# A change to a kernel

A Trainium2 kernel in raw Bass. Each change is traced through the code before it is run; then its result is given, and at the end why.

## The inputs

From the reference program:

~~~python
D_MODEL = 1024
BATCH = 1
SEQ = 512
DEPTH = 2
HEAD_DIM = 64
A_HEADS = 6
A_PAIRS = ((128, 1), (512, 4), (2048, 16))
B_HEADS = 4
B_QK_DIM = 32
B_V_DIM = 2 * B_QK_DIM
C_HEADS = 6
C_Q_LORA = 256
C_KV_LORA = 128
C_NOPE = 64
C_ROPE = 32
C_V = 64
ROPE_THETA = 10000.0
MIX_WIDTH = (A_HEADS + B_HEADS + C_HEADS) * HEAD_DIM
A_COLS = 3 * A_HEADS * HEAD_DIM
B_COLS = B_HEADS * (2 * 2 * B_QK_DIM + B_V_DIM)
C_COLS = C_Q_LORA + C_KV_LORA + C_ROPE
IN_COLS = A_COLS + B_COLS + C_COLS
NUM_BUCKETS = 32
MAX_DISTANCE = 2048
BIAS_HEADS = A_HEADS + B_HEADS
FF_DIM = -(-8 * D_MODEL // (3 * 256)) * 256
Q_BLOCK = 128
DEEPNORM_ALPHA = (2 * DEPTH) ** 0.25
DEEPNORM_BETA = (8 * DEPTH) ** -0.25
LN_EPS = 1e-5
LATENT_EPS = 1e-6
SUBLN_EPS = 1e-5
DEPTH_2 = 1
GRID_W = 64
CTX_LEN = 256
RET_HEADS = 4
RET_QK_DIM = 256
RET_V_DIM = 512
RET_CHUNK = 128
CONV_DIM = D_MODEL
CONV_WIDTH = 31
D_FF = 2816
ROPE_BASE = 10000.0
EPS = 1e-6
N_MOD = 9
RET_QK_W = RET_HEADS * RET_QK_DIM
def setup_inputs(seed=0):
    out = dict(first_inputs(seed))
    for name, value in second_inputs(seed + 1).items():
        if name != "x":
            out[name + "_2"] = value
    return out
def setup_inputs(seed=0):
    import zlib
    import numpy as np
    out = dict(_drawn_inputs(seed))
    spreads = {}
    factors = {'q_norm_g': 6.09, 'kv_norm_g': 3.589}
    for name, (base, spread) in spreads.items():
        noise = np.random.default_rng([zlib.crc32(name.encode()), seed]).standard_normal(out[name].shape)
        drawn = base * np.exp(spread * noise) if base else spread * noise
        out[name] = __import__('jax').numpy.asarray(drawn.astype(out[name].dtype))
    for name, factor in factors.items():
        out[name] = (out[name] * factor).astype(out[name].dtype)
    return out
~~~

## The kernel

This version passes the check below. Parts that the changes do not touch are left out, as marked.

~~~python
import math
from contextlib import ExitStack
import numpy as np
import concourse.bass as bass
from concourse import mybir
F32 = mybir.dt.float32
F32R = mybir.dt.float32r
ALU = mybir.AluOpType
ACT = mybir.ActivationFunctionType
ADD, SUB, MUL, MAX, MIN = ALU.add, ALU.subtract, ALU.mult, ALU.max, ALU.min
D = 1024
S = 512
# ... lines 13 to 17 left out
SEVEN = {"f0": 3, "f1": 3, "f2": 3, "f3": 3}
# ... lines 19 to 32 left out
def weight_plan():
# ... lines 34 to 46 left out
        t = cols(1152, 4)
        for i in range(2):
            panel(("qkB", l, i), "w_in", l, range(8), t[2 * i:2 * i + 2])
        panel(("vB", l), "w_in", l, range(8), cols(1664, 2))
        t = cols(0, 6)
        for i in range(3):
            panel(("qkA", l, i), "w_in", l, range(8), t[2 * i:2 * i + 2])
        for i in range(2):
            panel(("vA", l, i), "w_in", l, range(4 * i, 4 * i + 4), cols(768, 3))
        kr = list(range(2304, 2336))
        panel(("ckv", l), "w_in", l, range(8), cols(2176, 1) + [[-1] * 64 + kr + kr[16:] + kr[:16]])
        panel(("cq", l), "w_in", l, range(8), cols(1920, 2))
        uq = []
        for h in range(0, 6, 2):
            two = [list(range(96 * i, 96 * i + 96)) for i in (h, h + 1)]
            uq.append([c for own in two for c in own[:64]])
            uq.append([c for own in two for c in own[64:] + own[80:] + own[64:80]])
        kn = []
        for h in range(0, 6, 2):
            kn.append(list(range(128 * h, 128 * h + 64)) + list(range(128 * h + 128, 128 * h + 192)))
        vn = []
        for h in range(0, 6, 2):
            vn.append(list(range(128 * h + 64, 128 * h + 128)) + list(range(128 * h + 192, 128 * h + 256)))
        panel(("uk", l), "w_ukv", l, range(1), kn)
        panel(("uv", l), "w_ukv", l, range(1), vn)
        panel(("uq", l), "w_uq", l, range(2), uq)
        for f, n in ((0, 3), (3, 3), (6, 2)):
            panel(("woAB", l, f), "w_o", l, range(5), cols(128 * f, n))
        for f in (0, 4):
            panel(("woC", l, f), "w_o", l, range(5, 8), cols(128 * f, 4))
        ffn("f%d" % l, "w_gate", "w_up", "w_down", l, 0, 0)
    ffn("f2", "w_ffn1_in_2", "w_ffn1_in_2", "w_ffn1_out_2", 0, 0, FF)
    for h in range(HEADS):
        panel(("q", h), "w_in_2", 0, range(8), cols(256 * h, 2))
        panel(("k", h), "w_in_2", 0, range(8), cols(1024 + 256 * h, 2))
        for i in range(2):
            panel(("v", h, i), "w_in_2", 0, range(4 * i, 4 * i + 4), cols(2048 + 512 * h, 4))
        panel(("cv", 2 * h), "w_in_2", 0, range(8), [cols(6144 + 256 * h, 1)[0], cols(7168 + 256 * h, 1)[0]])
        for i in range(2):
            panel(("rg", h, i), "w_in_2", 0, range(8), cols(4096 + 512 * h + 256 * i, 2))
        panel(("cv", 2 * h + 1), "w_in_2", 0, range(8), [cols(6272 + 256 * h, 1)[0], cols(7296 + 256 * h, 1)[0]])
        for i in range(2):
            panel(("ro", h, i), "w_ret_out_2", 0, range(4 * h, 4 * h + 4), cols(512 * i, 4))
    for f in range(0, 8, 2):
        panel(("ga", f), "w_in_2", 0, range(8), cols(8192 + 128 * f, 2))
    for f in range(0, 8, 2):
        panel(("gb", f), "w_in_2", 0, range(8), cols(9216 + 128 * f, 2))
    for f in range(0, 8, 2):
        panel(("co", f), "w_conv_out_2", 0, range(8), cols(128 * f, 2))
    for f in range(0, 8, 2):
        panel(("wout", f), "w_out_2", 0, range(8), cols(128 * f, 2))
    ffn("f3", "w_ffn2_in_2", "w_ffn2_in_2", "w_ffn2_out_2", 0, 0, FF)
    at = 0
    for p in plan:
        p["blocks"] = len(p["ks"]) * len(p["tiles"])
        assert p["blocks"] <= 16
        p["at"] = at
        at += p["blocks"] * 128 * 128
    return plan, at
def lay_weights(inputs):
    plan, size = weight_plan()
    out = np.zeros(size, np.float32)
    for p in plan:
        srcs = p["src"] if isinstance(p["src"], tuple) else (p["src"],) * len(p["tiles"])
        view = out[p["at"]:p["at"] + p["blocks"] * 16384].reshape(128, len(p["ks"]), len(p["tiles"]), 128)
        k0, nk = p["ks"][0], len(p["ks"])
        for t, (src, cs) in enumerate(zip(srcs, p["tiles"])):
            w = inputs[src][p["layer"]][128 * k0:128 * (k0 + nk)]
            pad = sum(c < 0 for c in cs)
            if isinstance(cs, range):
                part = w[:, cs[0]:cs[-1] + 1]
            else:
                part = w[:, np.asarray(cs[pad:])]
            part = part.reshape(nk, 128, 128 - pad).transpose(1, 0, 2)
            if p["quarters"]:
                quarters = out[p["at"]:p["at"] + p["blocks"] * 16384].reshape(128, 4, 4, 128)
                quarters[:, 2 * t], quarters[:, 2 * t + 1] = part[:, 4:8], part[:, 0:4]
            else:
                view[:, :, t, pad:] = part
    return out
# ... lines 127 to 133 stand in the diff
    large = 16 + (np.log(df / np.float32(16)) / np.float32(math.log(128)) * np.float32(16)).astype(np.int32)
    bucket = np.where(d < 16, np.maximum(d, 0), np.minimum(large, 31))
    hot = np.zeros((34, 640), np.float32)
    for i in range(640):
        if d[i] >= 0:
            hot[bucket[i], i] = -1.0
        else:
            hot[32, i] = NEG
        c = int(0 <= d[i] <= 128) + int(d[i] >= 0 and d[i] % 4 == 0) + int(d[i] >= 0 and d[i] % 16 == 0)
        if d[i] >= 0:
            hot[33, i] = -math.log(c) if c else NEG
    rows = np.zeros((2, 10), np.float32)
    rows[0, :] = 1.0
    rows[1, :6] = 1.0
    p = np.arange(128)[:, None]
    caus = np.where(np.arange(128)[None, :] <= p, 0.0, NEG).astype(np.float32)
    caus = np.concatenate([np.zeros((128, 384), np.float32), caus], axis=1)
    inv = np.float32(10000.0) ** (-np.arange(16, dtype=np.float32) / np.float32(16))
    ang = np.arange(S, dtype=np.float32)[None, :] * inv[:, None].astype(np.float32)
    c, s = np.cos(ang), np.sin(ang)
    c, s = np.concatenate([c, c]), np.concatenate([-s, s])
    rope = np.stack([np.concatenate([c, s, c, s]), np.concatenate([s, s, s, s])], axis=1).astype(np.float32)
    inv2 = np.float32(10000.0) ** (-np.arange(0, 128, 2, dtype=np.float32) / np.float32(128))
    parts = []
    for n in (8, 64):
        ang = np.arange(n, dtype=np.float32)[None, :] * inv2[:, None]
        c, s = np.cos(ang), np.sin(ang)
        parts += [np.concatenate([c, c]), np.concatenate([-s, s])]
    rope2 = np.concatenate(parts, axis=1).astype(np.float32)
    xt = (np.arange(896)[None, :] - 384 - p).astype(np.float32)
    return {"mats": mats, "hot": hot, "rows": rows, "caus": caus, "rope": rope, "rope2": rope2, "xt": xt}
WO_TILES = ((0, ((0, 1, 2),)), (3, ((0,), (1,), (2,))), (6, ((0,), (1,))))
def attention_order():
    order = []
    heads_done = set()
    def put(*piece):
        order.append(piece)
    def tile(*name):
        for k in range(0, 8, 2):
            put(*name, k, k + 2)
            if k < 6:
                yield
    def first_kind():
        for n in range(3):
            put("prep", "qkA", n)
            for i in range(2):
                yield from tile("qkA mm", n, i)
                yield
                put("qkA out", n, i)
                yield
        for i in range(2):
            put("prep", "vA", i)
            for s in range(4):
                put("vA mm", i, s)
                yield
                put("vA out", i, s)
                yield
    def third_kind():
        put("prep", "ckv")
        yield from tile("ckv mm", 0)
        yield
        put("ckv out")
        yield
        for k, beside in enumerate((None, "latent", "latent mid", "latent out")):
            put("ckv mm", 1, 2 * k, 2 * k + 2)
            if beside:
                put(beside, "kv")
            yield
        put("k turned")
        put("prep", "cq")
        for i in range(2):
            for k in range(0, 8, 2):
                put("cq mm", i, k, k + 2)
                if (i, k) == (0, 2):
                    put("k rope")
                elif (i, k) in ((0, 4), (0, 6), (1, 0)):
                    put("kr copy", k // 2 - 2 if i == 0 else 2)
                yield
            put("cq out", i)
            yield
# ... lines 214 to 312 left out
def gate_turns(name, g, js, tags):
    if name == "f2" and g == 0:
        return [(0, 0, "c"), (1, 1, "c"), (0, 0, "x"), (1, 1, "x"), (2, 2, "c"), (2, 2, "x")] + [(j, j, "b") for j in js[3:]]
    if name == "f2":
        return [(jj, j, "b") for jj, j in enumerate(js)]
    return [(jj, j, t) for jj, j in enumerate(js) for t in tags]
def down_turns(name, g, tags):
    if name == "f2" and g == 3:
        return [(0, "x"), (0, "c"), (2, "x"), (2, "c"), (4, "x"), (6, "x"), (4, "c"), (6, "c")]
    return [(f, t) for f in range(0, 8, 2) for t in tags]
def first_turn(name, g, f, tag):
    return tag == ("c" if (name, g, f) == ("f2", 3, 6) else "x")
# ... lines 325 to 355 left out
        self.ap, self.before, self.full, self.free = ap, before, Event(), Event()
class Cell:
    def __init__(self, ap):
        self.ap, self.at, self.held, self.use = ap, 0, None, Use(ap, None)
        self.use.free = None
class Ring:
    def __init__(self, cells, uses, clock):
        self.cells, self.uses, self.clock = cells, uses, clock
    def take(self, *key):
        if key not in self.uses:
            c = min((c for c in self.cells if c.held is None), key=lambda c: c.at)
            self.clock[0] += 1
            c.at = self.clock[0]
            c.use = self.uses[key] = Use(c.ap, c.use.free)
        return self.uses[key]
    def hold(self, *key):
        if key not in self.uses:
            use = self.take(*key)
            next(c for c in self.cells if c.use is use).held = key
        return self.uses[key]
    def give(self, *key):
        for c in self.cells:
            if c.held == key:
                self.clock[0] += 1
                c.at, c.held = self.clock[0], None
    def of(self, *key):
        return self.uses.get(key) or Use(self.cells[0].ap, None)
class Pair:
    def __init__(self, name, parts, n):
        self.name, self.parts, self.n = name, parts, n
    def hi(self, k, lo=0, hi=None):
        return self.parts[0][:, k, lo:self.n if hi is None else hi]
    def lo(self, k, lo=0, hi=None):
        return self.parts[1][:, k, lo:self.n if hi is None else hi]
    def at(self, k, lo=0, hi=None):
        return self.hi(k, lo, hi), self.lo(k, lo, hi)
def raw(ap):
    return ap.bitcast(F32)
def build(nc, a, out):
    plan, _ = weight_plan()
    base = (nc.sbuf_base + 63) // 64 * 64
    KB = 1024
    ctx = ExitStack()
    with ctx:
        def sb(name, shape, kb, dt=F32):
            return nc.alloc_sbuf_tensor_at(name, shape, dt, offset=base + int(kb * KB))
        counts = []
        def count(name, step=1):
            counts.append(Count(ctx.enter_context(nc.semaphore(name)), step))
            return counts[-1]
        table = {}
        def ev(*key):
            if key not in table:
                table[key] = Event()
            return table[key]
        product = count("product")
        act_out, act_whi = count("act_out"), count("act_whi")
        dve_out, dve_wlo = count("dve_out"), count("dve_wlo")
        pool_out, pool_wlo = count("pool_out"), count("pool_wlo")
        w_landed = [count(f"w_landed{i}", 16) for i in range(2)]
        m_landed = [count(f"m_landed{i}", 16) for i in range(3)]
        w0_landed = [count(f"w0_landed{i}", 16) for i in range(4)]
        x_landed = [count(f"x_landed{i}", 16) for i in range(4)]
        k_landed = [count(f"k_landed{i}", 16) for i in range(9)]
        table_moved, ctx_landed, x_spilled, x_back = (count(n, 16) for n in ("table_moved", "ctx_landed", "x_spilled", "x_back"))
        ret_landed, cv_back, out_stored = (count(n, 16) for n in ("ret_landed", "cv_back", "out_stored"))
        cv_stored = [count(f"cv_stored{i}", 16) for i in range(2)]
        uses, clock = {}, [0]
        ps = ctx.enter_context(nc.psum_tensor("ps", [128, 4096], F32))
        banks = [Cell(ps[:, 512 * i:512 * i + 512]) for i in range(8)]
        PB, OB, AB, CB, ZB = (Ring(x, uses, clock) for x in (banks[:4], banks[4:], banks[:7], banks[2:7], banks[7:]))
        def pin(i, *key):
            if key not in uses:
                c = banks[i]
                clock[0] += 1
                c.at = clock[0]
                c.use = uses[key] = Use(c.ap, c.use.free)
            return uses[key]
        wraw = [sb(f"wraw{i}", [128, 2048], 8 * i) for i in range(2)]
        whi2, wlo2 = sb("whi", [128, 2, 2048], 16, F32R), sb("wlo", [128, 2, 2048], 32, F32R)
# ... lines 436 to 443 stand in the diff
        T0 = R + 22
        def v(name, i=0, n=1):
            return vec[:, VOFF[name] + i:VOFF[name] + i + n]
        sm_at = [0]
        def sm(n=1):
            sm_at[0] += n
            assert sm_at[0] <= 416
            return small[:, sm_at[0] - n:sm_at[0]]
        TB = sb("TB", [128, 11, 512], R)
        hot, hrow = sb("hot", [34, 640], T0 + 44), sb("hrow", [34, 10], T0 + 46.75)
        rope = sb("rope", [128, 2, 512], T0 + 79)
        cc = sm(16)
        dl = sb("dl", [128, DEPTH, 4, 32], T0 + 47)
        eps5, eps6 = sm(), sm()
        lam = [(sb(f"pr{l}", [128, 2, 32], T0 + 48 + 0.25 * l), sm(2), sm(2), sm(), sm(), sm()) for l in range(DEPTH)]
        csil = sm(16)
        csv = csil.rearrange("p (k n) -> p k n", n=2)
        MOD = sm(144)
        grow = sb("grow", [10, 640], T0 + 49)
        MW = [sb(f"MW{i}", [128, 2048], T0 + (28, 36, 63)[i]) for i in range(3)]
        c32 = sb("c32", [128, 8, 32], T0 + 60)
        mrow = [sb(f"mrow{i}", [128, 256], T0 + 61 + i) for i in range(2)]
        LATE_MODS = (34, 35)
        MWl = [sb(f"MWl{i}", [128, 2048], R + 56 + 8 * i) for i in range(2)]
        c32l = sb("c32l", [128, 8, 32], R + 72)
        mrowl = [sb(f"mrowl{i}", [128, 256], R + 80 + i) for i in range(2)]
        def mod_panel(m):
            return MWl[m % 2] if m in LATE_MODS else MW[m % 3]
        def mod_row(ms):
            return mrowl[0] if ms[0] in LATE_MODS else mrow[mod_groups.index(ms) % 2]
        QA, KA = sb("QA", [128, 3, 512], T0), sb("KA", [128, 3, 512], T0 + 6)
        VA = sb("VA", [128, 4, 384], T0 + 12)
        QB, KBt = sb("QB", [128, 2, 512], T0 + 18), sb("KBt", [128, 2, 512], T0 + 22)
        VB = sb("VB", [128, 4, 256], T0 + 26)
        QN, QR = sb("QN", [128, 3, 512], T0 + 18), sb("QR", [128, 3, 512], T0 + 24)
        KN = sb("KN", [128, 3, 512], 74)
        VC = sb("VC", [128, 3, 4, 128], 90)
        LQ = (sb("LQh", [128, 2, 512], T0 + 30, F32R), sb("LQl", [128, 2, 512], T0 + 34, F32R))
        LK = (sb("LKh", [128, 1, 512], T0 + 38, F32R), sb("LKl", [128, 1, 512], T0 + 40, F32R))
        KR = sb("KR", [128, 512], T0 + 42)
        PP = sb("PP", [128, 4, 512], T0 + 44)
        PT = sb("PT", [128, 2, 13, 128], T0 + 52)
        HB, SBS, SBR = sb("HB", [128, 2, 512], T0 + 65), sb("SBS", [128, 512], T0 + 69), sb("SBR", [128, 512], T0 + 75)
        LRK, LRQ = sb("LRK", [128, 512], T0 + 40), sb("LRQ", [128, 2, 512], T0 + 34)
        HID = (sb("HIDh", [128, 6, 512], T0, F32R), sb("HIDl", [128, 6, 512], T0 + 12, F32R))
        SIL = sb("SIL", [128, 2, 512], T0 + 24)
        nm, le, rl = sm(24), sm(24), sm(24)
        HC = sb("HC", [128, 8, 256], R)
        SQL = sb("SQL", [128, 8, 512], T0)
        HIDX = (sb("HIDXh", [128, 6, 768], R + 82, F32R), sb("HIDXl", [128, 6, 768], R + 100, F32R))
        HIDM = (sb("HIDMh", [128, 6, 512], R + 24, F32R), sb("HIDMl", [128, 6, 512], R + 36, F32R))
        UC1 = (sb("UC1h", [128, 8, 256], R + 66, F32R), sb("UC1l", [128, 8, 256], R + 74, F32R))
        SIL2, CACC = sb("SIL2", [128, 2, 512], R + 82), sb("CACC", [128, 256], R + 62)
        MODv = MOD.rearrange("p (i c w) -> p i c w", c=8, w=2)
        m1, m1c, m2, m2c, m3, g1, g1c, g3 = (sm(8) for _ in range(8))
        la, lb, lc, ld_, lg, nlg, b256, b512 = (sm(8) for _ in range(8))
        vmean = sm(6)
        TM = sb("tmp_m", [128, 4, 512], R + 32)
        TA, TC, TD = sb("tmp_a", [128, 4, 512], T0 + 71), sb("tmp_c", [128, 4, 512], 56), sb("tmp_d", [128, 4, 512], R)
        UC = (sb("UCh", [128, 8, 256], R + 8, F32R), sb("UCl", [128, 8, 256], R + 16, F32R))
        O_ = sb("O_", [128, 4, 512], 48)
        DT, DC = sb("DT", [128, 896], R), sb("DC", [128, 640], R + 3.5)
        YR = sb("YR", [128, 8, 512], R + 24)
        YIN, CA = sb("YIN", [128, 2, 542], R + 40), sb("CA", [128, 2, 512], R + 44.25)
        Q4 = R + 48.25
        Qr = (sb("Qh", [128, 2, 512], Q4, F32R), sb("Ql", [128, 2, 512], Q4 + 4, F32R))
        Kr = (sb("Kh", [128, 2, 512], Q4 + 8, F32R), sb("Kl", [128, 2, 512], Q4 + 12, F32R))
        Kx = (sb("Kxh", [128, 2, 256], Q4 + 16, F32R), sb("Kxl", [128, 2, 256], Q4 + 18, F32R))
        Vr = (sb("Vh", [128, 4, 512], Q4 + 20, F32R), sb("Vl", [128, 4, 512], Q4 + 28, F32R))
        Vx = (sb("Vxh", [128, 2, 512], Q4 + 36, F32R), sb("Vxl", [128, 2, 512], Q4 + 40, F32R))
        Pr = [(sb(f"Prh{i}", [128, 1, 512], Q4 + 44 + 4 * i, F32R), sb(f"Prl{i}", [128, 1, 512], Q4 + 46 + 4 * i, F32R))
              for i in range(2)]
        Gr = (sb("Gh", [128, 4, 512], Q4, F32R), sb("Gl", [128, 4, 512], Q4 + 8, F32R))
        XT, RP = sb("XT", [128, 896], R + 100.25), sb("RP", [128, 144], R + 103.75)
        SGB, CV = sb("SGB", [128, 8, 512], R + 40), sb("CV", [128, 8, 512], R + 72)
        YO = (sb("YOh", [128, 8, 512], R + 56, F32R), sb("YOl", [128, 8, 512], R + 88, F32R))
        T3 = (sb("T3h", [128, 8, 512], R + 48, F32R), sb("T3l", [128, 8, 512], R + 8, F32R))
        W3 = sb("W3", [128, 8, 512], R + 8)
        def token_sums(hi, lo, whole):
            return [None] + list(zip(hi, lo, whole))
        def quarters_of(t, n=256):
            return [t[:, k:k + 4, at:at + n] for k, at in ((0, 0), (4, n), (0, n), (4, 0))]
        def tiles_at(name, kb, dt=F32R):
            return [sb(f"{name}{i}", [128, 4, 256], x, dt)[:, :, :] for i, x in enumerate(kb)]
        apart_kb = sb("apart_kb", [128, 2, 6656], R + 20, F32R)[:, :, 0:512].rearrange("p a (b c) -> p a b c", c=256)
        lo1, lo0 = (range(101, 117, 4), range(66, 82, 4))
        W2, T2l = (sb(n, [128, 8, 768], R + 8, dt) for n, dt in (("W2", F32), ("T2l", F32R)))
        T2h = [sb(f"T2h{i}", [128, 4, 384], R + x, F32R)[:, :, :] for i, x in enumerate((32, 38, 66, 72))]
        B22 = (sb("B22h", [128, 4, 384], R + 44, F32R), sb("B22l", [128, 4, 384], R + 50, F32R))
        tokens_of = {"f2": token_sums(T2h, quarters_of(T2l, 384), quarters_of(W2, 384)),
                     "f0": token_sums(tiles_at("t0h", [R + 105, R + 109, R + 113, R + 93]), *(tiles_at(n, [R + x for x in lo0], dt)
                                                                                               for n, dt in (("t0l", F32R), ("t0w", F32)))),
                     "f1": token_sums(tiles_at("t1h", [R + 8, R + 12, R + 16]) + [apart_kb], *(tiles_at(n, [R + x for x in lo1], dt)
                                                                                                for n, dt in (("t1l", F32R), ("t1w", F32)))),
                     "f3": token_sums(*(quarters_of(t) for t in T3 + (W3,)))}
        whole_of = {"f0": X[:, :, :], "f1": X[:, :, :], "f2": W2[:, :, :], "f3": W3[:, :, :]}
# ... lines 540 to 546 stand in the diff
        SILs = Ring([Cell(SIL[:, i, :]) for i in range(2)], uses, clock)
        SIL1 = Ring([Cell(sb("SIL1", [128, 512], T0 + 26)[:, :])], uses, clock)
        SIL2s = Ring([Cell(SIL2[:, i, :]) for i in range(2)], uses, clock)
        SILF = Ring([Cell(sb(f"SILF{i}", [128, 768], R + 56 + 3 * i)[:, :]) for i in range(2)], uses, clock)
        SQM = Ring([Cell(TM[:, i, :]) for i in range(3)], uses, clock)
        SQA = Ring([Cell(TA[:, i, :]) for i in range(3)], uses, clock)
        SQC = Ring([Cell(TC[:, 0, :]), Cell(TC[:, 1, :])], uses, clock)
        SQD = Ring([Cell(TD[:, i, :]) for i in range(3)], uses, clock)
        VQC = Ring([Cell(TC[:, 2, :])], uses, clock)
        YINs = Ring([Cell(YIN[:, i, :]) for i in range(2)], uses, clock)
        CAs = Ring([Cell(CA[:, i, :]) for i in range(2)], uses, clock)
        ops = {}
        def pair(name, parts, n):
            ops[name] = Pair(name, parts, n)
            return ops[name]
        opIn = [pair(("in", l), A1, 512) for l in range(DEPTH)]
        opQ, opK = [pair(("lq", l), LQ, 512) for l in range(DEPTH)], [pair(("lk", l), LK, 512) for l in range(DEPTH)]
        opH, opN = [pair(("heads", l), A1, 512) for l in range(DEPTH)], [pair(("h", l), A1, 512) for l in range(DEPTH)]
        opHid = [pair(("hid", l), HID, 512) for l in range(DEPTH)]
        opX1, opX3, opU, opY = pair("x1", A1, 512), pair("x3", A1, 512), pair("u", A1, 512), pair("y", A1, 512)
        opC, opUC = pair("c1", UC1, 256), pair("uc", UC, 256)
        hidM, hidC, hidM3 = (pair(n, parts, w) for n, parts, w in (("hidm", [x[:, :, 0:512] for x in HIDX], 512),
                                                                   ("hidc", [x[:, :, 512:768] for x in HIDX], 256), ("hidm3", HIDM, 512)))
        opCv = pair("cv", YO, 512)
        opHd = [[pair((n, h), parts, w) for h in range(HEADS)]
                for n, parts, w in (("q", Qr, 512), ("k", Kr, 512), ("kx", Kx, 256), ("v", Vr, 512), ("vx", Vx, 512), ("g", Gr, 512))]
        opRq, opRk, opRkx, opRv, opRvx, opRg = opHd
        def ready(op, k, group=0):
            return ev("ready", op.name, k, group)
        stream = [p for p in plan if p["key"][0] != "mod"]
        index = {p["key"]: i for i, p in enumerate(stream)}
        mod_at = [p["at"] for p in plan if p["key"][0] == "mod"]
        POOL_LO = {index[k] for k in [("ro", h, 0) for h in range(HEADS)]
                   + [k for l in range(DEPTH) for k in [("ckv", l), ("cq", l), ("uk", l), ("uq", l), ("uv", l)]
                      + [("woAB", l, f) for f in (0, 3, 6)] + [("woC", l, 0)]]}
        class Panel:
            def __init__(self, key):
                p = stream[index[key]]
                self.i, self.nt, self.nk = index[key], len(p["tiles"]), len(p["ks"])
                self.n = 128 * p["blocks"]
            def block(self, k, t, n=1):
                o = (k * self.nt + t) * 128
                return whi[self.i % 2][:, o:o + 128 * n], wlo[self.i % 2][:, o:o + 128 * n]
        def width(i):
            return 128 * stream[i]["blocks"]
        def split_width(i):
            return 1536 if stream[i]["quarters"] else width(i)
        mod_points, mod_place = {}, [None] * 36
        left = list(range(36))
        FIRST_MODS = (0, 19, 34)
        unturned, mod_groups, mod_group = [], [], {}
        def mod_point(point, n, place, last=False):
            got = mod_points[point] = []
            together = point[0] in ("f0", "f1")
            ms = tuple(left.pop(0) for _ in range(n))
            for m in ms:
                mod_group[m] = ms
                if m + 3 < 36 and mod_place[m + 3] is None:
                    mod_place[m + 3] = place
            if ms and not together:
                got.append(("make", ms))
            got.extend(("turn", k) for k in unturned)
            unturned.clear()
            if ms and together:
                got.append(("make", ms))
            if ms:
                mod_groups.append(ms)
                unturned.append(ms)
                got.append(("row", ms))
            if last:
                got.extend(("turn", k) for k in unturned)
                unturned.clear()
        mod_place[34:36] = [index["wout", 4]] * 2
        for first, layer in zip(FIRST_MODS, range(DEPTH)):
            mod_place[first:first + 3] = [index["woC", layer, 4]] * 3
        mod_point(("ln1", 0, 0), 2, index["gu", "f0", 0])
        mod_point(("ln1", 0, 1), 2, index["gu", "f0", 0])
        for j, n in ((1, 2), (3, 2), (5, 2), (7, 2), (9, 2), (10, 1)):
            mod_point(("f0", j), n, index["gu", "f0", j] + 1)
        mod_point(("ln2", 0, 0), 2, index["qkB", 1, 0])
        mod_point(("ln2", 0, 1), 2, index["qkB", 1, 0])
        mod_point(("qkB", 1), 0, index["qkB", 1, 0], last=True)
        mod_point(("ln1", 1, 0), 2, index["gu", "f1", 0])
        mod_point(("ln1", 1, 1), 2, index["gu", "f1", 0])
        for j, n in ((1, 2), (3, 2), (5, 2), (6, 1)):
            mod_point(("f1", j), n, index["gu", "f1", j] + 1)
        mod_point(("ln2", 1, 0), 2, index["gu", "f2", 0])
        mod_point(("ln2", 1, 1), 2, index["gu", "f2", 0])
        mod_point(("rms1",), 0, index["gu", "f2", 0], last=True)
        mod_point(("ffn2",), 2, None)
        mod_point(("f3", 0), 0, None, last=True)
# ... lines 638 to 699 left out
        def tensor(e):
# ... lines 701 to 711 left out
            def two(p, op, tiles, names, ring=PB, k0=0, group=0, early=False, half=None):
# ... lines 713 to 727 left out
                for k in range(0 if early else p.nk):
# ... lines 729 to 735 left out
                    if half and k == 3:
                        last.then_inc(half.by(product), 1)
                used(p, bs[-1].full)
            def apart(p, op, tiles, names, k0=0, group=0, between=None, half=None):
                for t, name in zip(tiles, names):
# ... lines 741 to 744 left out
                    for k in range(p.nk):
                        e.wait_ge(ready(op, k0 + k, group))
                        last = mm3(b.ap, p.block(k, t), op.at(k0 + k), k == 0, k == p.nk - 1)
                        if half and (k, t) == (3, tiles[-1]):
                            last.then_inc(half.by(product), 1)
                    last.then_inc(b.full.by(product), 1)
                used(p, b.full)
            def tokens(p, op, k0, k1, bs, final=True):
                n = 128 * p.nt
                for k in range(k0, k1):
                    e.wait_ge(ready(op, k))
                    for st, b in enumerate(bs):
# ... lines 757 to 761 left out
                        elif k == k1 - 1 and st == len(bs) - 1 and final:
                            last.then_inc(ev("half", p.i).by(product), 1)
                if final:
                    used(p, bs[-1].full if k1 == 8 else ev("half", p.i))
            def mods(*point):
                ring = OB if point[0] in ("f0", "f1", "ffn2", "f3") else CB if point[0] == "ln1" else AB
# ... lines 768 to 786 left out
            def sum_of(ring, key, n, parts):
                b = ring.take(*key)
                e.wait_ge(b.before, ev("mats"))
                for i, (src, made, after) in enumerate(parts):
                    e.wait_ge(made)
                    last = mm(b.ap[:, 0:n], ones, src, start=i == 0, stop=i == len(parts) - 1)
# ... lines 793 to 817 left out
            def attention(l):
# ... lines 819 to 841 left out
                for what, *x in order:
# ... lines 843 to 862 left out
                    elif what == "turn":
                        kd, h, i = x
                        b, q = AB.take("t", l, kd, h, i), PRs.of("p", l, kd, h, i, 0)
                        e.wait_ge(b.before, ev("mats"), ev("prob", l, kd, h, i))
                        for kt in range(i + 1):
                            last = e.do.transpose(b.ap[:, 128 * kt:128 * kt + 128], q.ap[:, 128 * kt:128 * kt + 128], ident)
# ... lines 869 to 885 left out
                    elif what == "sub" and x[1] == 1:
                        b = AB.hold("sub", l, x[0])
                        e.wait_ge(b.before, ev("sub sq", l, x[0]), ev("mats"))
                        mm(b.ap, half, SBS[:, :], start=True, stop=True).then_inc(b.full.by(product), 1)
# ... lines 890 to 930 left out
            def seven(name, op):
# ... lines 932 to 940 left out
                def mixed(q):
                    if q in (0, 1):
                        return lambda k: tuple(w[:, q, 128 * k:128 * k + 128] for w in third_fourth)
                    if name == "f2":
                        return lambda k: tuple(w[:, 4 * (q - 2) + k, :] for w in mix_of[name])
                    return lambda k: tuple(w[:, 2 * (q - 2) + k // 2, 128 * (k % 2):128 * (k % 2) + 128] for w in mix_of[name])
                def tokens(k0, n0):
                    if (name, n0) == ("f2", 384):
                        return lambda k: tuple(x[:, k, :] for x in B22)
                    return lambda k: op.at(k0 + k, n0, n0 + (384 if name == "f2" else 256))
# ... lines 951 to 956 left out
                def fifth(j):
                    five = OB.take("five", name, j)
                    e.wait_ge(five.before, ev("mix lo", name, j, 1), ev("tokens lo", name, 1))
                    return block(five.ap[:, 0:256], mixed(3), mixed_tokens(1), True).then_inc(five.full.by(product), 1)
                def others(j):
# ... lines 962 to 967 left out
                    ev("used mix", name, j, 1).same(OB.of("five", name, j).full)
# ... lines 969 to 981 left out
                def wide_fifth(j):
                    five = OB.take("five", name, j)
                    e.wait_ge(five.before, ev("mix lo", name, j, 1), ev("tokens lo", name, 1))
                    block(five.ap[:, 0:384], mixed(3), mixed_tokens(1), True).then_inc(five.full.by(product), 1)
                def wide_others(j):
# ... lines 987 to 992 left out
                    ev("used mix", name, j, 1).same(OB.of("five", name, j).full)
# ... lines 994 to 1005 left out
                if name == "f2":
                    return wide_first, wide_others
                return first, others
            def gates(name, tag, op, j, between=None):
                p, names = panel("gu", name, j), [("gate", name, tag, j), ("up", name, tag, j)]
                if op.n == 512 and j == SEVEN[name] - 1:
                    apart(p, op, (0, 1), names, between=between, half=ev("upper half read", name))
# ... lines 1013 to 1025 left out
            def ffn(name, streams, beside=None, behind=None):
                first, others = seven(name, streams[0][1])
                for g, js in enumerate(HIDDEN):
                    for jj, j, tag in gate_turns(name, g, js, [t for t, _, _ in streams]):
                        if name != "f2":
# ... lines 1031 to 1033 left out
                        elif not (name == "f2" and tag == "c" and j < 2):
# ... lines 1035 to 1039 left out
                    for f, tag in down_turns(name, g, [t for t, _, _ in streams]):
                        hid = dict((t, hid) for t, _, hid in streams)[tag]
                        opens = name != "f2" and f == 6 and g < 3
                        each = apart if opens or (g, f, tag) == (3, 6, "x") else two
                        if name != "f2":
# ... lines 1045 to 1047 left out
                        if (name, f, tag) == ("f2", 6, "x") and g < 3:
# ... lines 1049 to 1053 left out
            for l in range(DEPTH):
# ... lines 1055 to 1070 left out
                if l + 1 == DEPTH:
                    ffn("f1", [("x", opN[l], opHid[l])], behind=(1, 2))
                else:
                    ffn("f0", [("x", opN[l], opHid[l])])
# ... lines 1075 to 1079 left out
            gates("f2", "c", opC, 0)
            gates("f2", "c", opC, 1, lambda: late_squares(("rms1",), 0, 6, (None, 6, 7)))
            mods("rms1")
            for j in range(2):
                OB.give("gate", "f2", "c", j)
# ... lines 1085 to 1087 left out
            ffn("f2", [("x", opX1, hidM), ("c", opC, hidC)], beside=mix_sums)
# ... lines 1089 to 1160 left out
            ffn("f3", [("x", opX3, hidM3)])
            square_total(("fin",), TD[:, 3, :], SQD)
        def scalar(e):
# ... lines 1164 to 1325 left out
            def mixed_high(name, j, h):
                was = earlier.get((name, j))
                e.wait_ge(ev("mixed", name, j, 3 - h), ev("used mix", name, was, h) if was else
                          ev("upper half read", name) if h and name != "f2" else ev("used", index["gu", name, j] - 1))
# ... lines 1330 to 1332 left out
            def token_high(name, i):
                e.wait_ge(ev("tokens", name, i), PB.of("modp", mod_group[35]).full if name == "f3" else OB.of("gate", "f2", "c", 2).full if name == "f2" and i > 2 else None)
# ... lines 1335 to 1337 left out
            def seven(name, op, hid, ring, beside=None):
# ... lines 1339 to 1356 left out
                def keep_fifth(j):
                    five, q = OB.of("five", name, j), fives[name].take("five kept", name, j)
                    e.wait_ge(five.full, q.before)
                    act(q.ap, five.ap[:, 0:256], ACT.Copy, bias=0.0, scale=1.0).then_inc(five.free.by(act_out), 1)
                    q.full.same(five.free)
# ... lines 1362 to 1409 left out
            def wide(name, streams, ring, last):
# ... lines 1411 to 1432 left out
                def keep_fifth(j):
                    five, q = OB.of("five", name, j), fives[name].take("five kept", name, j)
                    e.wait_ge(five.full, q.before)
                    act(q.ap, five.ap[:, 0:384], ACT.Copy, bias=0.0, scale=1.0).then_inc(five.free.by(act_out), 1)
                    q.full.same(five.free)
# ... lines 1438 to 1508 left out
            for l in range(DEPTH):
# ... lines 1510 to 1558 left out
                at(*(("gu", "f2", 0) if l + 1 == DEPTH else ("qkB", 1, 0)))
# ... lines 1560 to 1579 left out
            wide("f2", {"x": (opX1, hidM), "c": (opC, hidC)}, SILF, mix_squares)
# ... lines 1581 to 1733 left out
            emit(opX3, TD, ("ffn2",), 512, lambda c: mod(6, c, 0), ("ffn2",), {5: lambda: at("gu", "f3", 0)}, whole_of["f3"])
# ... lines 1735 to 1738 left out
            seven("f3", opX3, hidM3, SIL2s, last_squares)
            rstd(OB.of("sq sum", "fin"), TD[:, 3, :], 512, 1024, eps6, ("fin",), OB.of("sq sum", "fin").full)
        def vector(e):
# ... lines 1742 to 1918 left out
            def token_mix(name, op):
# ... lines 1920 to 1922 left out
                e.wait_ge(*(ev("whole", op.name, c) for c in range(8)), ev("whole context") if name == "f2" else None)
# ... lines 1924 to 1936 left out
            def seven(name, op, hid, add, ring, beside=iter(()), within=None):
                def add_fifth(j):
                    q, two_halves = fives[name].of("five kept", name, j), halves(name, j)[:, 1:4:2, :]
# ... lines 1940 to 2002 left out
            def wide(name, streams, adders, ring, beside):
# ... lines 2004 to 2012 left out
                def add_fifth(j):
                    q, b, right = fives[name].of("five kept", name, j), PB.of("gate right", name, j), PB.of("up right", name, j)
# ... lines 2015 to 2129 left out
            for l in range(DEPTH):
# ... lines 2131 to 2194 left out
                at(*(("gu", "f2", 0) if l + 1 == DEPTH else ("qkB", 1, 0)))
# ... lines 2196 to 2211 left out
            both = [("x", opX1, hidM, gain_add("f2", g1, ev("gain", 2, 0), lambda c: ev("x", "ln2", 1, c))),
                    ("c", opC, hidC, gain_add("f2c", g1c, ev("gain", 2, 1), lambda c: ev("ctx landed"), HC, 256))]
            wide("f2", {"x": (opX1, hidM), "c": (opC, hidC)}, {x[0]: x[3] for x in both}, SILF, decays())
            for c in range(8):
                ev("x", "mix", c).same(ev("x", "f2", 3, c))
                ev("ctx", c).same(ev("x", "f2c", 3, c))
            emit(X, opU, TM, ("mix",), 512, lambda c: m2[:, c:c + 1], lambda c: mod(3, c, 0), [ev("gain", 4, 0)] + mod_ready(3),
                 lambda: adds("f2", 3, 6, "c", both))
# ... lines 2220 to 2406 left out
            at("gu", "f3", 0)
# ... lines 2408 to 2412 left out
            seven("f3", opX3, hidM3, gain_add("f3", g3, ev("gain", 8, 0), lambda c: ev("x", "ffn2", c)), SIL2s, last_gain())
            for c in range(8):
                ev("x", "fin", c).same(ev("x", "f3", 3, c))
# ... lines 2416 to 2418 left out
        def gpsimd(e):
            dma, tt = e.do.dma_start, e.do.tensor_tensor
            loads = [("hot", hot[:, :], a["hot"]), ("rel", hrow[0:32, :], a["rel_bias"]), ("rows", hrow[32:34, :], a["rows"]),
                     ("caus", TB[:, 10, :], a["caus"]), ("mats", mats[:, :], a["mats"]), ("vec", vec[:, :], a["vec"]),
# ... lines 2423 to 2498 left out
            e.wait_ge(ev("rs", "mix"), PB.of("dn", "f2", "c", 3, 7).full)
# ... lines 2500 to 2579 left out
def lay_inputs(inputs):
    f = {k: np.asarray(x) for k, x in inputs.items()}
    def feat(x, n):
        return x.reshape(n, 128).T
    V = np.zeros((128, NVEC), np.float32)
# ... lines 2585 to 2587 left out
    for l in range(DEPTH):
# ... lines 2589 to 2592 left out
        put("subln", np.concatenate([f["subln_g"][l], f["subln_g"][l]])[:, None], l)
# ... lines 2594 to 2599 left out
    dec = np.concatenate([f["ret_decay_f_2"][0], f["ret_decay_b_2"][0]])
    put("decay", np.broadcast_to(dec[None, :], (128, 8)))
    put("sel", (np.arange(128)[:, None] % 32 == np.arange(4)[None, :]).astype(np.float32))
    m = {"xT": f["x"][0].T.reshape(8, 128, S).transpose(1, 0, 2),
         "ctxT": f["ctx_2"][0].T.reshape(8, 128, SC).transpose(1, 0, 2),
         "cc": np.stack([f["c_2"][0].reshape(8, 128), f["c_ctx_2"].reshape(8, 128)], axis=-1).transpose(1, 0, 2),
         "vec": V, "rel_bias": f["rel_bias"],
         "dl": np.broadcast_to(f["diff_lambda"][None], (128, DEPTH, 4, 32)),
         "wstream": lay_weights(f)}
    m.update(constants())
    return {k: np.ascontiguousarray(x, dtype=np.float32) for k, x in m.items()}
# ... lines 2611 to 2624 left out
~~~

## The check

Each version is built for the chip and then run in the instruction-level simulator with its race detector on. The run must end, and the outputs must be finite and agree with the reference within bounds. A version can fail by a data race, a semaphore race, a deadlock, NaN or inf, wrong values, a read of memory that it has not written, or a refusal by the build. The simulator fills memory that was never written with NaN and refuses most reads of bytes that still belong to an earlier tile. The race detector takes semaphore waits and drains, with what follows from them, as order. Queue order serves between TensorE's matmuls and transposes, except in the row-tile case below; on another engine it does not order a compute instruction's write after an earlier compute instruction's read, whatever the distance. It also counts as data races, when nothing orders them, two engines on one PSUM bank and 32-partition quadrant, reads included; two matmuls from different row tiles of one tiling mode into one bank and quadrant; and two Pool instructions in which different Q7 cores both read or both write the same 16 partitions, the cores being counted from each operand's start partition. A wait on an engine's compute instruction covers its earlier compute instructions. Most reads of SBUF or PSUM bytes last written under another tensor's name are refused, padding included.

## Change 1, to the kernel above

~~~diff
--- before.py
+++ after.py
@@ -127,7 +127,7 @@
 def constants():
     eye = np.eye(128, dtype=np.float32)
     half = np.kron(np.eye(2), np.ones((64, 64))).astype(np.float32)
-    mats = np.concatenate([eye, eye[::-1], np.ones((128, 128), np.float32), half], axis=1)
+    mats = np.concatenate([np.ones((128, 128), np.float32), eye, half], axis=1)
     x = np.arange(640)
     d = 511 - x
     df = np.maximum(d, 1).astype(np.float32)
@@ -436,8 +436,8 @@
         whi, wlo = ([w[:, i, :] for i in range(2)] for w in (whi2, wlo2))
         X = sb("X", [128, 8, 512], 48)
         A1 = (sb("A1h", [128, 8, 512], 64, F32R), sb("A1l", [128, 8, 512], 80, F32R))
-        mats = sb("mats", [128, 512], 96)
-        ident, flip, ones, half = (mats[:, 128 * i:128 * i + 128] for i in range(4))
+        mats = sb("mats", [128, 384], 96)
+        ones, ident, half = (mats[:, 128 * i:128 * i + 128] for i in range(3))
         vec = sb("vec", [128, NVEC], 98)
         small = sb("small", [128, 416], 100)
         R = 101.75
@@ -540,7 +540,7 @@
         mix_of = {n: tuple(x[:, 0:8, 384:512] if n == "f2" else x[:, 0:4, 256:512] for x in A1) for n in SEVEN}
         def tile_ring(*kb):
             return Ring([Cell(sb(f"five{x}", [128, 256], x)[:, :]) for x in kb], uses, clock)
-        fives = {"f2": Ring([Cell(sb(f"wide five{i}", [128, 384], R + 62 + 1.5 * i)[:, :]) for i in range(2)], uses, clock), "f0": tile_ring(R + 117), "f1": tile_ring(96), "f3": tile_ring(R + 80, R + 81)}
+        fives = {"f2": Ring([Cell(sb(f"wide five{i}", [128, 384], R + 62 + 1.5 * i)[:, :]) for i in range(2)], uses, clock), "f0": tile_ring(R + 117), "f1": tile_ring(97), "f3": tile_ring(R + 80, R + 81)}
         third_fourth = tuple(w[:, :, 1536:2048] for w in (whi2, wlo2))
         PRs = Ring([Cell(PP[:, i, :]) for i in range(4)], uses, clock)
         PR2 = Ring([Cell(sb(f"PQ{i}", [128, 512], kb)[:, :]) for i, kb in enumerate(T0 + 30 + 2 * i for i in range(4))], uses, clock)
~~~

### Trace

1. The diff, in order.
- `constants()`: `mats` goes from four 128-column blocks (eye, reversed eye, ones, half) to three (ones, eye, half), so 512 columns become 384.
- SBUF: `mats` at 96 KB shrinks from [128, 512] to [128, 384]. The names become `ones, ident, half`, and `flip` is gone.
- `fives["f1"]`: its one cell moves from 96 KB to 97 KB, so tensor `five96` becomes `five97`, [128, 256]. No semaphore, PSUM bank or ring length changes.

2. Do the host columns match the slices? `np.concatenate([ones, eye, half], axis=1)` puts ones in 0:128, eye in 128:256 and half in 256:384. The unpacking gives `ones` i=0, `ident` i=1, `half` i=2, each `mats[:, 128 * i:128 * i + 128]`. They agree one for one. The load `("mats", mats[:, :], a["mats"])` covers 128 x 384 on both sides, with the input taken from `m.update(constants())`. How the DRAM input is declared is left out; the printed side has equal shapes.

3. Who still needs `flip`? The printed TensorE reads of the matrices are `ones` in `sum_of`, `ident` in the attention "turn", and `half` in "sub". No printed line reads `flip`. The cut listing keeps the use sites of the other three names and none of that one, so a NameError has no line to support it.

4. Bytes per partition.
- `mats`: 384 x 4 = 1536 bytes, 96 to 97.5 KB. `ones` is at 96 to 96.5, `ident` at 96.5 to 97, `half` at 97 to 97.5.
- `five97`: 256 x 4 = 1024 bytes, 97 to 98 KB.
- Neighbours: `VC` is 3 x 4 x 128 x 4 = 6 KB from 90, ending at 96; `A1l` runs 80 to 96; `vec` starts at 98.
So the cell stays below `vec`, and of the printed tensors it lies only over `half` and half a KB that is now free. Before, the cell covered ident and flip. The name does not collide: the other cells format R+117 = 218.75, R+80 = 181.75 and R+81 = 182.75.

5. The victim has changed from ident to half: is `half` read after the f1 cell is written? Its printed read is `mm(b.ap, half, SBS[:, :], start=True, stop=True)` inside `attention(l)`. The many `half=` keywords in `two`, `apart` and `gates` are events, not the matrix. For l = 0, attention precedes `ffn("f0", ...)`, whose cell is at R+117 = 218.75 KB, so `half` remains intact for l = 1. Attention for l = 1 is the last, DEPTH being 2, and `ffn("f1", ...)` follows. The later programs f2, rms, retention and f3 show no `half` matrix. No read of bytes under a foreign name appears.

6. Is the write ordered after the last `half` read? ScalarE's `keep_fifth` does `e.wait_ge(five.full, q.before)` and then writes `q.ap`. The ring's first use has no earlier free event, so `five.full` carries the order. That event is incremented by TensorE in `fifth`: `block(five.ap[:, 0:256], ...).then_inc(five.full.by(product), 1)`, issued after attention(1). The Trainium skill's TensorE page states that matmuls start and end in program order, so this completion covers the earlier `half` matmul. Later trips keep the ring's own `before` and free events; the middle and last j reuse the same single cell unchanged. The write-after-read question closes on that wait.

7. `ones` now sits at 96 KB, where the old cell lay. Late sums such as `("fin",)` use `sum_of` after f1. The new cell begins at 97, so `ones` is last written by the mats DMA, and `e.wait_ge(b.before, ev("mats"))` orders it. `ident` also survives f1 now; its "turn" reads wait on `ev("mats")` as well. Any unseen late reader of `ident` would gain rather than lose.

8. Legality: ScalarE writes fp32 SBUF at a 4-byte aligned address. The matmul operands are 128 x 128 from partition 0. `add_fifth` takes the cell by ring lookup, `fives[name].of("five kept", name, j)`, and so follows the move.

9. The riskiest new access is ScalarE's `five97` write over `half`. It closes on `five.full`, which comes after all attention matmuls, and on the absence of a later `half` read in the printed lines. The remaining doubt is a left-out use of `flip` or of `half`. The forecast is that the version passes.

Verdict before the run: it passes the check (chance of passing: 92 in 100).

### Result

The version passed the check. It also gave the right result on a Trainium2 chip.

## Why change 1 passed

A near version read memory that it had not written, or went out of bounds:

~~~text
RuntimeError: Attempt to read data for sbuf tensor mats_56 (id: 13) accessed memory that's potentially conflicting with
  - five96_185 (line 401, 
~~~

From that version to this one:

~~~diff
--- before.py
+++ after.py
@@ -128,5 +128,5 @@
     eye = np.eye(128, dtype=np.float32)
     half = np.kron(np.eye(2), np.ones((64, 64))).astype(np.float32)
-    mats = np.concatenate([eye, np.ones((128, 128), np.float32), half], axis=1)
+    mats = np.concatenate([np.ones((128, 128), np.float32), eye, half], axis=1)
     x = np.arange(640)
     d = 511 - x
@@ -438,5 +438,5 @@
         A1 = (sb("A1h", [128, 8, 512], 64, F32R), sb("A1l", [128, 8, 512], 80, F32R))
         mats = sb("mats", [128, 384], 96)
-        ident, ones, half = (mats[:, 128 * i:128 * i + 128] for i in range(3))
+        ones, ident, half = (mats[:, 128 * i:128 * i + 128] for i in range(3))
         vec = sb("vec", [128, NVEC], 98)
         small = sb("small", [128, 416], 100)
@@ -541,5 +541,5 @@
         def tile_ring(*kb):
             return Ring([Cell(sb(f"five{x}", [128, 256], x)[:, :]) for x in kb], uses, clock)
-        fives = {"f2": Ring([Cell(sb(f"wide five{i}", [128, 384], R + 62 + 1.5 * i)[:, :]) for i in range(2)], uses, clock), "f0": tile_ring(R + 117), "f1": tile_ring(96), "f3": tile_ring(R + 80, R + 81)}
+        fives = {"f2": Ring([Cell(sb(f"wide five{i}", [128, 384], R + 62 + 1.5 * i)[:, :]) for i in range(2)], uses, clock), "f0": tile_ring(R + 117), "f1": tile_ring(97), "f3": tile_ring(R + 80, R + 81)}
         third_fourth = tuple(w[:, :, 1536:2048] for w in (whi2, wlo2))
         PRs = Ring([Cell(PP[:, i, :]) for i in range(4)], uses, clock)
~~~

The easiest place to break is the aliasing of `mats` by the one-cell ring of `f1`. In the passing version `ones` lies at 96 to 96.5 KB, `ident` at 96.5 to 97 and `half` at 97 to 97.5. The cell `tile_ring(97)` takes 256 x 4 = 1024 bytes, 97 to 98, so it overwrites `half` and half a KB of nothing.

The only printed read of the `half` matrix is the "sub" matmul in `attention(l)`, and the last attention comes before `ffn("f1", ...)`. ScalarE writes the cell only after `e.wait_ge(five.full, q.before)`, and `five.full` is incremented by a later TensorE matmul.

The near version kept `ident, ones, half` with `tile_ring(96)`. That cell covers 96 to 97, which is `ident` and `ones`. The printed read of `ones` is in `sum_of`; `square_total(("fin",), ...)` runs after f1 and presumably calls it, though its body is left out. The message names a read of `mats` that conflicts with `five96`; it does not print the reading instruction, so a `sum_of` matmul is likely. A read of `ident` is ruled out, since the kernel before the change also put `five96` over it and passed, and `half` lies outside 96 to 97; the block read was therefore `ones`.

The deciding rule is the stated check: most reads of SBUF or PSUM bytes last written under another tensor's name are refused.

The trace in hindsight. The forecast was right. Steps 5 and 7 decided it: the cell's victim is `half`, whose last printed read precedes f1, while `ones` stays clear at 96 to 96.5 KB.

The byte sums recount: 384 x 4 = 1536, 256 x 4 = 1024, and R + 117 = 218.75.

Steps 3, 5 and 6 rested partly on left-out lines: the missing uses of `flip`, the absence of a later `half` read, and the call order inside the layer loop. The result settles the first two doubts for the simulator, and the right result on the chip agrees.

To carry over. When a constant table that a later scratch cell overlaps is shrunk or reordered, work out in bytes which block the cell now covers, and check that block's last read against the cell's first write.
